# A change to a kernel

A Trainium2 kernel in Tile. Each change is traced through the code before it is run; then its result is given, and at the end why.

## The inputs

From the reference program:

~~~python
D_MODEL = 1024
BATCH = 1
SEQ = 512
DEPTH = 2
N_MIXERS = 2
SB_HEADS = 16
SB_HEAD_DIM = D_MODEL // SB_HEADS
Q_BLOCK = 128
D_RNN = (D_MODEL * 5) // 4
LRU_BLOCKS = 10
LRU_BLOCK_W = D_RNN // LRU_BLOCKS
CONV_W = 4
LRU_C = 8.0
D_FF = ((8 * D_MODEL // 3 + 127) // 128) * 128
N_SUB = 3
MACARON_W = 0.5
EPS = 1e-6
N_SB_LAYERS = (DEPTH + 1) // 2
N_LRU_LAYERS = DEPTH // 2
HEAD_DIM = 64
ROPE_THETA = 10000.0
RMS_EPS = 1e-6
N_BRANCH = 3
A_HEADS = 6
A_WIDTH = A_HEADS * HEAD_DIM
A_BLOCK = 256
A_TOPK = 3
A_QCHUNK = 32
B_HEADS = 6
B_WIDTH = B_HEADS * HEAD_DIM
B_KV_DIM = HEAD_DIM
B_TOPK = 256
B_IDX_HEADS = 4
B_IDX_DIM = HEAD_DIM
B_QCHUNK = 128
C_GROUPS = ((128, 1), (512, 4), (2048, 16))
C_SLOTS = 4
C_HEADS = C_SLOTS * len(C_GROUPS)
C_WIDTH = C_SLOTS * HEAD_DIM
C_BLOCK = 128
IN_WIDTH = sum(IN_SPLITS)
IN_OFFSETS = tuple(int(o) for o in np.cumsum(IN_SPLITS)[:-1])
_drawn_inputs = setup_inputs
def setup_inputs(seed=0):
    out = dict(first_inputs(seed))
    for name, value in second_inputs(seed + 1).items():
        if name != "x":
            out[name + "_2"] = value
    return out
def setup_inputs(seed=0):
    import zlib
    import numpy as np
    out = dict(_drawn_inputs(seed))
    spreads = {}
    factors = {'lru_b_r': 5.628, 'norm_g_2': 5.272, 'final_norm_g_2': 2.808}
    for name, (base, spread) in spreads.items():
        noise = np.random.default_rng([zlib.crc32(name.encode()), seed]).standard_normal(out[name].shape)
        drawn = base * np.exp(spread * noise) if base else spread * noise
        out[name] = jnp.asarray(drawn.astype(out[name].dtype))
    for name, factor in factors.items():
        out[name] = (out[name] * factor).astype(out[name].dtype)
    return out
~~~

## The kernel

This version passes the check below. Parts that the changes do not touch are left out, as marked.

~~~python
import contextlib
import heapq
import numpy as np
import concourse.bass as bass
from concourse import mybir
import concourse._compat as _compat
def _warn_once_fixed(msg, *args, **kwargs):
    pass
_compat.warn_once_per_call_stack = _warn_once_fixed
_compat.log.warn_once_per_call_stack = _warn_once_fixed
try:
    bass.log.warn_once_per_call_stack = _warn_once_fixed
# ... lines 13 to 18 left out
OP = mybir.AluOpType
S = 512
D = 1024
KD = 8
DFF = 2816
KF = 22
# ... lines 25 to 38 left out
    return np.concatenate([s + ROPE for s in starts])
def _each(br, *names):
    return [f"{n}{br}{m}" for m in range(KD) for n in names]
HYBRID_ORDER = (
    "idx vab aqk0 aqk1 ag0 aqk2 ag1 ag2 cv0 cqk00 cqk01 cg0 cg1 cv1 mg00 br00 mg01 br01 cqk10 mg02 br02 mg03 br03 "
# ... lines 44 to 52 stand in the diff
        gu = [("ffn_w_gu", (l, i), span(128 * f + (DFF if u else 0))) for f in range(KF) for u in (0, 1)]
        n = FIRST[l, i]
        jobs = [("first", gu[:n], KD)]
        jobs += [(f"gu{j}", [gu[j]], KD) for j in range(n, 2 * KF)]
        jobs += [(f"dn{m}", [("ffn_w_down", (l, i), span(128 * m))], KF) for m in range(KD)]
        segs.append((f"ffn{l}{i}", jobs, mods))
    def mod(l, s, j, a, b):
        return ((l, s, j), a, b)
    ffn(0, 0, [mod(0, 0, 2, 0.16, 0.28), mod(0, 1, 1, 0.28, 0.40), mod(0, 1, 0, 0.40, 0.52), mod(0, 1, 2, 0.52, 0.64),
               mod(0, 2, 1, 0.68, 0.78), mod(0, 2, 0, 0.78, 0.88), mod(0, 2, 2, 0.88, 0.98)])
# ... lines 63 to 66 left out
    jobs = [("first", [q(0), k(0), q(1), k(1)], KD)]
    for o in STICK_ORDER:
        n = int(o[-1])
        if o[0] == "v":
            jobs.append((o, [("sb_w_qkv", (0,), span(2 * D + 512 * n, 512))], KD))
        else:
            jobs.append((o, [q(n), k(n)], KD))
    for part, pairs in enumerate(STICK_PARTS):
        jobs += [(f"wo{part}{m}", [("sb_w_o", (0,), span(128 * m))], pairs) for m in range(KD)]
    segs.append(("sb", jobs, []))
# ... lines 77 to 97 left out
    for l in range(2):
        def w(cols):
            return ("w_in_2", (l,), cols)
        jobs = []
        ab = np.concatenate([span(O_AV, 384), span(O_BV, 64), span(O_IW, 4), np.full(60, -1)])
        jobs.append(("idx", [w(ropecols(O_BK, O_IK)), w(ropecols(O_IQ, O_IQ + 64)), w(ropecols(O_IQ + 128, O_IQ + 192))], KD))
        jobs.append(("vab", [w(ab)], KD))
# ... lines 105 to 116 left out
        for br, (name, kt) in enumerate((("w_br_a_2", 3), ("w_br_b_2", 3), ("w_br_c_2", 2))):
            for m in range(KD):
                todo[f"mg{br}{m}"] = [w(span(O_MG + D * br + 128 * m))], KD
                todo[f"br{br}{m}"] = [(name, (l,), span(128 * m))], kt
        for m in range(KD):
            todo[f"out{m}"] = [("w_out_2", (l,), span(128 * m))], KD
# ... lines 123 to 129 stand in the diff
    for name, jobs, _ in segs:
        for job in jobs:
# ... lines 132 to 138 stand in the diff
    return range(job[2]) if isinstance(job[2], int) else job[2]
def layout(segs):
    slots, chunk_span = [], []
    for name, jobs, mods in segs:
        a = len(slots)
        for job in jobs:
            for kt in rows_of(job):
                for arr, ix, cols in job[1]:
                    n = len(cols) // 128
                    assert len(slots) % n == 0, (name, job[0])
                    for j in range(n):
                        slots.append((arr, ix, kt, cols[128 * j:128 * j + 128]))
        chunk_span.append((a / 8, len(slots) / 8))
    while len(slots) % 8:
        slots.append(None)
    entries = []
    at = {}
    for (name, jobs, mods), (a, b) in zip(segs, chunk_span):
        for vec, f0, f1 in mods:
# ... lines 158 to 168 stand in the diff
    entries = entries[:n]
    out = np.zeros((len(entries), 128, 1024), np.float32)
    for i, e in enumerate(entries):
        if e[0] in ("mod", "col"):
            (l, s, j), kt = e[1], e[2]
            c0 = (s * 3 + j) * D
            m = arrays["mod_w"][l]
            if e[0] == "mod":
                out[i] = m[128 * kt:128 * kt + 128, c0:c0 + D]
            else:
                m = m[:, c0 + 128 * kt:c0 + 128 * kt + 128]
                out[i] = m.reshape(KD, 128, 128).transpose(1, 0, 2).reshape(128, 1024)
            continue
        for j, t in enumerate(e[1]):
            if t is None:
                continue
            arr, ix, kt, cols = t
# ... lines 186 to 189 left out
            keep = cols >= 0
            n_ = int(keep.sum())
            if n_ and (cols[:n_] == cols[0] + np.arange(n_)).all():
# ... lines 193 to 203 left out
def pack_vecs(a):
    cols = [a["c"].reshape(-1), a["mod_b"].reshape(-1), a["norm_g"].reshape(-1), a["final_norm_g"].reshape(-1),
# ... lines 206 to 208 left out
def constants():
    p = np.arange(128)[:, None]
    j = np.arange(128)[None, :]
    ident = np.eye(128, dtype=np.float32)
# ... lines 213 to 217 left out
    rc = np.cos(ang[:, f]).T.astype(np.float32)
    rs = (np.sin(ang[:, f]).T * sign).astype(np.float32)
# ... lines 220 to 227 left out
    return {
        "k_ident": ident,
# ... lines 230 to 233 left out
CONST_SHAPES = {"k_ident": (128, 128), "k_rope": (128, 1024), "k_mask": (128, 1152), "k_stick": (128, 512)}
class Gen:
    def __init__(self, it):
        self.it = it
        self.done = False
class Kern:
# ... lines 240 to 246 stand in the diff
    def __init__(self, tc, io, upto=None):
        self.tc, self.nc, self.io = tc, tc.nc, io
        self.upto = upto
        self.vt = 0.0
# ... lines 251 to 255 left out
    def spawn(self, it, delay=0.0):
        g = Gen(it)
        if delay <= 0:
            self.step(g)
        else:
            self.seq += 1
            heapq.heappush(self.heap, (self.vt + delay, self.seq, g))
        return g
# ... lines 264 to 271 left out
    def pump(self):
        while self.heap and self.heap[0][0] <= self.vt:
            _, _, g = heapq.heappop(self.heap)
            self.step(g)
    def drain(self, cond=lambda: False):
        while self.heap and not cond():
            self.vt = max(self.vt, self.heap[0][0])
            _, _, g = heapq.heappop(self.heap)
            self.step(g)
    def need(self, cond):
        self.pump()
        if not cond():
            self.drain(cond)
        assert cond()
    def name(self, base):
        self.uid += 1
        return f"{base}_{self.uid}"
    def t(self, base="t", cols=512, dt=F32):
        return self.arena.tile([128, cols], dt, name=self.name(base), tag="t", bufs=self.NSLOT)
    def wide(self):
        return self.arena.tile([128, 1664], F32R, name=self.name("wide"), tag="wide", bufs=4)
    def tiny(self, base="s", cols=16, dt=F32):
        return self.small.tile([128, cols], dt, name=self.name(base), tag="s", bufs=40)
    def bank(self, tag):
        self.need(lambda: self.live[tag] < self.BANKS[tag])
        self.live[tag] += 1
        return self.psum.tile([128, 512], F32, name=self.name(tag), tag=tag, bufs=self.BANKS[tag])
    def get(self, tag):
        me = object()
        line = self.lines[tag]
        line.append(me)
        while line[0] is not me or self.live[tag] >= self.BANKS[tag]:
            yield 0.2
        line.pop(0)
        return self.bank(tag)
    def rel(self, tag, n=1):
        self.live[tag] -= n
    def mm(self, out, lhsT, rhs, start, stop, cost=None):
        if cost is None:
            n = 1
            for x in rhs.shape[1:]:
                n *= x
            cost = max(0.119, n * 0.00042)
            if lhsT.dtype == F32:
                cost = max(0.23, n * 0.00168)
        self.nc.tensor.matmul(out, lhsT, rhs, start=start, stop=stop, skip_group_check=True)
        self.vt += cost
    def transpose(self, out, in_):
        self.nc.tensor.transpose(out, in_, self.ident[:in_.shape[0], :in_.shape[0]])
        self.vt += 0.119
    def split(self, src, base="h", engine=None):
        h = self.t(base + "H", dt=F32R)
        self.nc.scalar.copy(h, src)
        l = self.t(base + "L", dt=F32R)
        (engine or self.nc.vector).tensor_tensor(l, src, h.bitcast(F32), OP.subtract)
        return h, l
    def stream_init(self, entries):
        self.entries = entries
        self.e_dma = 0
        self.e_conv = 0
        self.raws = {}
        self.parts = {}
# ... lines 334 to 340 stand in the diff
        self.pool_low = 0.0
        self.pool_credit = 0.0
    def stream_dma(self):
# ... lines 344 to 353 stand in the diff
                self.in_ring += 1
            else:
                break
            self.raws[self.e_dma] = raw
            self.e_dma += 1
    def stream_step(self):
# ... lines 360 to 375 stand in the diff
                    nc.vector.scalar_tensor_tensor(a, w, c, a, OP.mult, OP.add)
            if kt == KD - 1:
                self.full.add(vec)
# ... lines 379 to 399 stand in the diff
                self.pool_credit += self.pool_low
                eng = nc.vector
                if self.pool_credit >= 1.0:
                    self.pool_credit -= 1.0
                    eng = nc.gpsimd
# ... lines 405 to 427 stand in the diff
                nc.vector.tensor_scalar(a, w, c, None, OP.mult)
# ... lines 429 to 434 stand in the diff
    def take(self, n):
        c, o = divmod(self.slot, 4)
        self.ahead(c)
        self.parts.pop(c - 1, None)
        self.slot += n
        h, l = self.parts[c]
        return h[:, 128 * o:128 * (o + n)], l[:, 128 * o:128 * (o + n)]
    def job(self, name):
        j = self.jobs.pop(0)
        assert j[0] == name, (j[0], name)
        return j
    def proj(self, name, mov, tags=("mm",) * 4):
        job = self.job(name)
        n = len(job[1])
        rows = list(rows_of(job))
        ps = [self.bank(tags[j]) for j in range(n)]
        for i, kt in enumerate(rows):
            xh, xl = mov(kt)
            for j in range(n):
                wh, wl = self.take(1)
                self.mm(ps[j], wh, xh, i == 0, False)
                self.mm(ps[j], wh, xl, False, False)
                self.mm(ps[j], wl, xh, False, i == len(rows) - 1)
                self.pump()
        return ps
    def proj_tok(self, name, stat, banks):
        job = self.job(name)
        n = len(job[1][0][2])
        for kt in range(KD):
            wh, wl = self.take(n // 128)
            for b in range(4):
                out, first = banks[b]
# ... lines 467 to 471 left out
    def mod_end(self, vec, ps, m=0):
        l, s, j = vec
        nc = self.nc
        if vec not in self.mods:
            self.mods[vec] = self.modp.tile([128, 8], F32, name=self.name("mod"), tag="mod", bufs=10)
        n = ps.shape[1]
        out = self.mods[vec][:, m:m + n]
        nc.vector.tensor_tensor(out, ps, self.vec("mod_b", 8 * (9 * l + 3 * s + j) + m, n), OP.add)
        if j == 1:
            nc.vector.scalar_tensor_tensor(out, out, 1.0, self.vec("norm_g", 8 * (3 * l + s) + m, n), OP.add, OP.mult)
        elif j == 2:
            nc.vector.tensor_scalar(out, out, 1.0, 1.0 if s == 1 else 0.5, OP.add, OP.mult)
    def mod_vec(self, vec):
        ps = self.bank("T")
        a = self.acc.pop(vec)
        for m in range(KD):
            self.mm(ps[:, m:m + 1], a[m // 4][:, 128 * (m % 4):128 * (m % 4) + 128], self.ones[:, 0:1], m == 0, True)
        self.mod_end(vec, ps[:, 0:8])
        self.rel("T")
    def vec(self, name, a=0, n=None):
        o, w = VECS[name]
        return self.vecs[:, o + a:o + a + (w - a if n is None else n)]
    def square(self, m):
        nc = self.nc
        for key in range(2 if self.twice else 1):
            q = self.t("sq" if m == 0 else "sqt")
            if key:
                nc.scalar.activation(q, self.x[m], AF.Square, scale=self.vec("final_norm_g", m, 1))
            elif m == KD - 1 or self.quick:
                nc.scalar.activation(q, self.x[m], AF.Square)
            else:
                nc.gpsimd.tensor_tensor(q, self.x[m], self.x[m], OP.mult)
# ... lines 504 to 510 stand in the diff
    def rsqrt(self, v):
        nc = self.nc
        i = self.tiny("ri", 4, I32)
        nc.vector.tensor_scalar(i, v.bitcast(I32), 1, None, OP.logical_shift_right)
        y = self.tiny("ry", 4)
        nc.vector.tensor_scalar(y.bitcast(I32), i, -1.0, float(0x5F3759DF), OP.mult, OP.add)
        t = self.tiny("rt", 4)
        for _ in range(3):
            nc.vector.tensor_tensor(t, y, y, OP.mult)
            nc.vector.scalar_tensor_tensor(t, t, -0.5, v, OP.mult, OP.mult)
            nc.vector.scalar_tensor_tensor(y, t, 1.5, y, OP.add, OP.mult)
        return y
    def spread(self, y, tag):
        d = self.t("diag")
        for b in range(4):
            self.nc.vector.tensor_scalar(d[:, 128 * b:128 * b + 128], self.ident, y[:, b:b + 1], None, OP.mult)
        ps = self.bank(tag)
        return d, ps
    def spread_mm(self, d, ps):
        for b in range(4):
            self.mm(ps[:, 128 * b:128 * b + 128], self.ones, d[:, 128 * b:128 * b + 128], b == 0, True)
    def mean_eps(self, st):
        v = self.tiny("v", 4)
        self.nc.vector.tensor_scalar(v, st, 1.0 / D, 1e-6, OP.mult, OP.add)
        return v
    def stats(self, tag="z"):
        nc = self.nc
        st = self.bank(tag)
        n = 2 if self.twice else 1
        for key in range(n):
# ... lines 541 to 546 left out
        if self.twice:
# ... lines 548 to 550 left out
            nc.vector.tensor_scalar(v, v, 1e-6, None, OP.add)
            y = self.rsqrt(v)
            nc.vector.tensor_tensor(y, y, ys[0], OP.mult)
            ys.append(y)
        return st, ys
    def last_norm(self):
        nc = self.nc
        st, (y,) = self.stats()
        self.rel("z")
        d, bc = self.spread(y, "o")
        self.spread_mm(d, bc)
        g = self.vec("final_norm_g_2")
        for m in range(KD):
            o = self.t("out")
            nc.vector.scalar_tensor_tensor(o, self.x[m], g[:, m:m + 1], bc, OP.mult, OP.mult)
            nc.sync.dma_start(self.io["out"][m], o)
        self.rel("o")
    def h_high(self, kt, gs, shift, bc):
        nc = self.nc
        t = self.t("ht")
        nc.vector.scalar_tensor_tensor(t, self.x[kt], gs[:, kt:kt + 1], bc, OP.mult, OP.mult)
        h = self.t("hH", dt=F32R)
        l = self.t("hL", dt=F32R)
        s = shift[:, kt:kt + 1]
# ... lines 575 to 667 stand in the diff
        g = self.gain[:, m:m + 1]
        h = self.t("gH", dt=F32R)
        l = self.t("gL", dt=F32R)
        nc.scalar.activation(h, self.x[m], AF.Identity, scale=g)
        nc.vector.scalar_tensor_tensor(l, self.x[m], g, h.bitcast(F32), OP.mult, OP.subtract)
        self.hnext.append((h, l))
        if self.save:
            d = self.dram.tile([128, 512], F32, name=self.name("xd"), tag="xd", bufs=2 * KD)
            nc.sync.dma_start(d, self.x[m])
            self.xd.append(d)
    def begin(self, l, s, tags):
        nc = self.nc
        scale, shift = self.mods[l, s, 1], self.mods[l, s, 0]
        hu, self.hnext, self.gain = self.hnext, [], None
        self.h = []
        job = self.job("first")
# ... lines 684 to 690 stand in the diff
            self.rel("o")
            d, bc = self.spread(self.rsqrt(v), "o")
            yield self.CHAIN[1]
            self.spread_mm(d, bc)
            self.inv = self.t("inv")
            nc.scalar.copy(self.inv, bc)
            yield self.CHAIN[2]
            low = None
            for kt in range(KD):
                nxt = self.h_high(kt, scale, shift, bc)
                if low:
                    low()
                low = nxt
                if kt == KD - 1:
                    low()
                    self.rel("o")
                yield 1.3
        with self.tc.manual_schedule():
            g = self.spawn(factors())
            ps = [self.bank(tags[j]) for j in range(n)]
            for kt in range(KD):
                xh, xl = hu[kt]
                for j in range(n):
                    wh, wl = self.take(1)
                    self.mm(ps[j], wh, xh, kt == 0, False)
                    self.mm(ps[j], wh, xl, False, False)
# ... lines 717 to 732 stand in the diff
        nc = self.nc
        s = 2 * i
# ... lines 735 to 757 stand in the diff
            yield 0.8
            lo = low[f] if f < 12 else self.t("aL", dt=F32R)
# ... lines 760 to 783 stand in the diff
            self.need(lambda: kt in act)
            return act[kt]
        gate = self.mod_of((l, s, 2))
        if i == 0:
            self.gain = self.mod_of((l, 1, 1))
        else:
            self.gain = self.mod_of((1, 0, 1)) if l == 0 else self.fgain
        for m in range(KD):
            ps, = self.proj(f"dn{m}", mov)
            nc.vector.scalar_tensor_tensor(self.x[m], ps, gate[:, m:m + 1], self.x[m], OP.mult, OP.add)
            self.rel("mm")
            self.whole(m)
            self.mods_done()
    def mod_of(self, vec):
        if vec not in self.mods:
            self.mod_vec(vec)
        return self.mods[vec]
    def mods_done(self):
        for vec in list(self.full):
            self.mod_of(vec)
        self.full.clear()
# ... lines 805 to 825 left out
    def join(self, out, ps, e, view=lambda ap: (ap, ap)):
# ... lines 827 to 864 left out
        ps = yield from self.get("o")
        pt = self.pt.pop(head)
        for kt in range(4):
# ... lines 868 to 870 left out
    def stick(self):
# ... lines 872 to 909 left out
        def qk_evac(p, qp, kp, late=(None, None), tag="mm"):
# ... lines 911 to 920 left out
        def unit(pk):
# ... lines 922 to 945 left out
            T = yield from self.get("T")
# ... lines 947 to 974 left out
        ps, late = self.begin(0, 1, ("z", "z", "mm", "mm"))
        self.spawn(qk_evac(0, *ps[:2], late[:2], "z"))
        self.spawn(qk_evac(1, *ps[2:], late[2:]))
        self.spawn(driver())
        self.pool_low = 0.5
        for name in STICK_ORDER:
            n = int(name[-1])
            if name[0] == "v":
                banks = [self.bank("mm") for _ in range(4)]
                self.proj_tok(name, stat, [(b, True) for b in banks])
                self.spawn(v_evac(n, banks))
            else:
                qp, kp = self.proj(name, self.hmov)
                self.spawn(qk_evac(n, qp, kp))
        self.h = None
        gate = self.mod_of((0, 1, 2))
        split = {}
        def mov(kt):
            self.need(lambda: kt in O)
            if kt not in split:
                split[kt] = self.split(O[kt], "o")
            return split[kt]
# ... lines 997 to 1002 stand in the diff
                self.rel("mm")
# ... lines 1004 to 1010 stand in the diff
        lam = self.vec("lam")
        t = [self.const.tile([128, KR], F32, name=f"lru{i}") for i in range(6)]
        nc.scalar.activation(t[0], lam, AF.Abs)
        nc.scalar.activation(t[0], t[0], AF.Exp, scale=-1.0)
        nc.scalar.activation(t[0], t[0], AF.Ln, bias=1.0)
        nc.vector.tensor_scalar(t[1], lam, -1.0, 0.0, OP.mult, OP.max)
        nc.vector.tensor_tensor(t[1], t[1], t[0], OP.add)
        nc.vector.tensor_scalar(t[2], t[1], 0.5 * 8.0, None, OP.mult)
        nc.vector.tensor_scalar(t[3], t[2], -1.0, None, OP.mult)
        nc.vector.tensor_scalar(t[4], self.vec("b_r"), 0.5, None, OP.mult)
        nc.vector.tensor_scalar(t[5], self.vec("b_i"), 0.5, None, OP.mult)
        self.sp4, self.nsp4, self.hbr, self.hbi = t[2:]
    def lru(self):
# ... lines 1024 to 1026 left out
        def conv(n, ps, late=None, tag="mm"):
            x = xc[n] = self.t("xc")
            if late is not None:
                t = self.t("xt")
                nc.vector.tensor_tensor(t, ps, self.inv, OP.mult)
                self.rel(tag)
                yield 0.6
                nc.scalar.activation(t, t, AF.Identity, bias=late)
# ... lines 1035 to 1094 left out
        ps, late = self.begin(1, 1, tags)
        for n in range(4):
            self.spawn(conv(n, ps[n], late[n], tags[n]))
        late = []
        for name in [j[0] for j in self.jobs]:
# ... lines 1100 to 1118 left out
            else:
# ... lines 1120 to 1123 left out
                def mov(kt):
                    self.need(lambda: kt in y)
                    return y[kt]
# ... lines 1127 to 1138 left out
    def rope(self, ps, view=None):
# ... lines 1140 to 1158 left out
    def softmax(self, pk, key, mask, store=None, normal=True):
        nc = self.nc
        z = (yield from self.get("z"))
        T = self.t("T")
# ... lines 1163 to 1166 left out
        for i, (head, b, ks) in enumerate(pk):
# ... lines 1168 to 1170 left out
            at = (mx[:, i:i + 1], sm[:, i:i + 1]) if store is None else store(head, b)
# ... lines 1172 to 1183 left out
        for i, (c, w, at) in enumerate(segs):
# ... lines 1185 to 1192 left out
        ps = (yield from self.get("T"))
# ... lines 1194 to 1196 left out
    def hybrid(self, l):
# ... lines 1198 to 1202 left out
        inv = {}
        self.pool_low = 0.5
# ... lines 1205 to 1208 left out
        waiting, queue = list(PAIRS), []
# ... lines 1210 to 1220 left out
        def factors():
            st, ys = self.stats(tag="o")
            self.rel("o")
            y = ys[-1]
            d, bc = self.spread(y, "o")
            self.spread_mm(d, bc)
            inv["row"] = self.t("inv")
            nc.scalar.copy(inv["row"], bc)
            nc.vector.tensor_tensor(self.rc, self.rc, bc, OP.mult)
            nc.vector.tensor_tensor(self.rs, self.rs, bc, OP.mult)
            self.rel("o")
            if self.twice:
                d, bc = self.spread(ys[0], "o")
                self.spread_mm(d, bc)
                inv["x"] = self.t("inv")
                nc.scalar.copy(inv["x"], bc)
                self.rel("o")
            self.twice = False
            yd = self.dram.tile([4, 128], F32, name=self.name("yd"), tag="yd", bufs=2)
            y2 = self.iwp.tile([128, 12], F32, name=self.name("y2"), tag="y2", bufs=2)
            nc.vector.tensor_copy(y2[:, 0:4], y)
            nc.vector.tensor_scalar(y2[:, 8:12], y, 1.0 / 16.0, None, OP.mult)
            nc.sync.dma_start(yd.rearrange("b p -> p b"), y2[:, 0:4])
            nc.sync.dma_start(y2[:, 4:8], yd.rearrange("a (i r) -> (a i) r", r=4))
            inv["token"], inv["dilated"], inv["sixteenth"] = y2[:, 0:4], y2[:, 4:8], y2[:, 8:12]
# ... lines 1246 to 1276 left out
        def pair_evac(kind, j, qp, kp, view=None):
# ... lines 1278 to 1280 left out
            while waiting[0] != f"{kind}{j}":
# ... lines 1282 to 1288 left out
            waiting.pop(0)
# ... lines 1290 to 1303 left out
        def choose():
            for b in (1, 2, 3):
                w = 128 * (b + 1)
                acc = self.t("pick")
# ... lines 1308 to 1507 left out
        ps = self.proj("idx", self.hmov)
# ... lines 1509 to 1557 left out
        for name in HYBRID_ORDER[2:]:
            kind, p = name.rstrip("0123456789"), [int(c) for c in name if c.isdigit()]
            if kind in ("aqk", "bq", "cqk"):
                key, j = ("AB"[kind == "bq"], p[0]) if kind != "cqk" else (f"C{p[0]}", p[1])
# ... lines 1562 to 1565 left out
            elif name == "cv0":
                banks = [self.bank("mm") for _ in range(2)]
                cols = [banks[b // 2][:, 256 * (b % 2):256 * (b % 2) + 256] for b in range(4)]
# ... lines 1569 to 1591 left out
        def mov(kt):
            self.need(lambda: type(merged[kt]) is tuple)
            return merged[kt]
# ... lines 1595 to 1610 left out
    def run(self):
        tc, nc = self.tc, self.nc
        with contextlib.ExitStack() as es:
            ent = es.enter_context
            self.const = ent(tc.tile_pool(name="const", bufs=1))
            self.modp = ent(tc.tile_pool(name="modp", bufs=1))
            self.small = ent(tc.tile_pool(name="small", bufs=1))
            self.iwp = ent(tc.tile_pool(name="iwp", bufs=1))
            self.wpool = ent(tc.tile_pool(name="wpool", bufs=1))
            self.arena = ent(tc.tile_pool(name="arena", bufs=1))
            self.psum = ent(tc.tile_pool(name="psum", bufs=1, space=bass.MemoryType.PSUM))
            self.dram = ent(tc.tile_pool(name="dram", bufs=1, space=bass.MemoryType.DRAM))
            self.body()
    def body(self):
# ... lines 1625 to 1627 left out
        self.segs = {n: list(j) for n, j, _ in segs}
        self.late = first_slots(segs)
        self.mods = {}
        self.twice = False
        self.quick = False
        self.sq = {}
        self.gain, self.save, self.hnext, self.xd = None, False, [], []
        self.vecs = self.const.tile([128, NVEC], F32, name="vecs")
# ... lines 1636 to 1642 stand in the diff
                    nc.sync.dma_start(self.io["out"][m], self.x[m])
                return True
        for l in range(2):
            for i in range(2):
                self.jobs = self.segs[f"ffn{l}{i}"]
                if (l, i) == (1, 1):
                    self.twice = self.save = True
                    self.fgain = self.modp.tile([128, 8], F32, name="gain")
                    nc.vector.tensor_tensor(self.fgain, self.vec("final_norm_g"), self.vec("norm_g_2", 0, 8), OP.mult)
# ... lines 1652 to 1656 left out
                if l == 0:
                    self.jobs = self.segs["sb"]
                    self.stick()
                else:
                    self.lru_consts()
                    self.jobs = self.segs["lru"]
                    self.lru()
                if shown("sb" if l == 0 else "lru"):
# ... lines 1665 to 1672 left out
def kernel(**inputs):
# ... lines 1674 to 1684 left out
    io = {n: nc.dram_tensor(n, v.shape, mybir.dt.from_np(v.dtype), kind="ExternalInput").ap() for n, v in arrays.items()}
    io["out"] = nc.dram_tensor("out", (KD, 128, S), F32, kind="ExternalOutput").ap()
# ... lines 1687 to 1691 left out
~~~

## The check

Each version is built for the chip and then run in the instruction-level simulator with its race detector on. The run must end, and the outputs must be finite and agree with the reference within bounds. A version can fail by a data race, a semaphore race, a deadlock, NaN or inf, wrong values, a read of memory that it has not written, or a refusal by the build. The simulator fills memory that was never written with NaN and refuses most reads of bytes that still belong to an earlier tile. Tile gives a tile its slot at its first write; tiles of one tag take their slots in the order in which the code first writes them, while other ready work may be reordered; a deadlock over slots is found when the kernel is built.

## Change 1, to the kernel above

~~~diff
--- before.py
+++ after.py
@@ -44,9 +44,10 @@
     "cqk11 mg04 br04 bq0 mg05 br05 cqk20 mg06 br06 bq1 cqk21 mg07 br07 bq2 bg0 bg1 bg2").split()
 HYBRID_ORDER += _each(2, "mg") + _each(2, "br") + _each(1, "mg") + _each(1, "br") + [f"out{m}" for m in range(KD)]
 PAIRS = "A0 A1 A2 C00 C01 C10 C11 B0 C20 C21 B1 B2".split()
-FIRST = {(0, 0): 6, (0, 1): 3, (1, 0): 3, (1, 1): 3}
+FIRST = {(0, 0): 6, (0, 1): 4, (1, 0): 4, (1, 1): 4}
 STICK_ORDER = "v0 qk2 qk3 qk4 qk5 v1 qk6 qk7".split()
 STICK_PARTS = range(0, 6), range(6, 8)
+START = "c0 w0 c1 w1 c2 c3 w2 c4 w3 c5 c6 w4 c7 w5 m0 m1 w6 m2 m3 m4 w7 m5 m6 m7"
 def segments():
     segs = []
     def ffn(l, i, mods):
@@ -123,7 +124,7 @@
         jobs = jobs[:2] + [(n,) + todo[n] for n in HYBRID_ORDER[2:]]
         segs.append((f"hy{l}", jobs, []))
     return segs
-LATE = {"sb": (0, 1), "ffn01": (0, 2), "ffn10": (1, 0), "lru": (1, 1), "ffn11": (1, 2)}
+LATE = {"ffn00": (0, 0), "sb": (0, 1), "ffn01": (0, 2), "ffn10": (1, 0), "lru": (1, 1), "ffn11": (1, 2)}
 def first_slots(segs):
     out = {}
     slot = 0
@@ -132,7 +133,9 @@
             for kt in rows_of(job):
                 for j, (_, _, cols) in enumerate(job[1]):
                     if name in LATE and job[0] == "first":
-                        out[slot] = (LATE[name], kt, j, len(job[1]))
+                        out[slot] = (LATE[name], kt, j)
+                    elif name == "ffn00" and job[0] in ("gu6", "gu7"):
+                        out[slot] = ((0, 0), kt, int(job[0][2:]))
                     slot += len(cols) // 128
     return out
 def rows_of(job):
@@ -158,11 +161,16 @@
             for kt in range(KD):
                 c = int(a + (b - a) * (f0 + (f1 - f0) * (kt + 0.5) / KD))
                 at.setdefault(c, []).append(("mod", vec, kt))
+    for e in START.split():
+        kt = int(e[1:])
+        if e[0] == "w":
+            entries.append(("w", slots[8 * kt:8 * kt + 8]))
+        else:
+            entries.append(("col", (0, 0, 1), kt) if e[0] == "c" else ("mod", (0, 0, 0), kt))
+    n = sum(e[0] == "w" for e in START.split())
     for c in range(len(slots) // 8):
-        for kt in range(KD):
-            if c == FIRST[0, 0] * kt // 8:
-                entries += [("col", (0, 0, j), kt) for j in (1, 0)]
-        entries.append(("w", slots[8 * c:8 * c + 8]))
+        if c >= n:
+            entries.append(("w", slots[8 * c:8 * c + 8]))
         entries += at.get(c, [])
     return entries
 def pack(entries, arrays, n=None):
@@ -240,7 +248,8 @@
     NSLOT = 76
     RAW = 4
     PAIRS_IN = 3
-    CHAIN = 2.6, 4.0, 1.0
+    KEEP = 8
+    CHAIN = 3.4,3.0,1.0
     PACE = {"S": 3.5, "A": 7.0, "B": 8.0, "C0": 7.0, "C1": 7.0, "C2": 7.0}
     AHEAD = 4
     BANKS = {"mm": 4, "z": 2, "T": 1, "o": 1}
@@ -334,7 +343,7 @@
         self.slot = 0
         self.w_conv = 0
         self.acc = {}
-        self.cols, self.ncols = {}, 0
+        self.cols, self.ncols, self.n_w, self.kept = {}, 0, 0, []
         self.in_ring = 0
         self.full = set()
         self.wshift = {}
@@ -344,10 +353,16 @@
         nc = self.nc
         while self.e_dma < len(self.entries):
             src = self.io["ws"][self.e_dma]
-            if self.entries[self.e_dma][0] == "col":
+            e = self.entries[self.e_dma]
+            if e[0] == "col" or e[0] == "w" and self.n_w < self.KEEP:
                 raw = [self.t("col"), self.t("col")]
+                self.n_w += e[0] == "w"
                 for j in range(2):
                     nc.sync.dma_start(raw[j], src[:, 512 * j:512 * j + 512])
+                if e[0] == "col":
+                    x = self.t("x")
+                    nc.sync.dma_start(x, self.io["xT"][e[2]])
+                    self.x.append(x)
             elif self.in_ring < self.RAW:
                 raw = self.wpool.tile([128, 1024], F32, name=self.name("raw"), tag="raw", bufs=self.RAW)
                 nc.sync.dma_start(raw, src)
@@ -360,16 +375,18 @@
         self.stream_dma()
         e = self.entries[self.e_conv]
         raw = self.raws.pop(self.e_conv)
-        if e[0] != "col":
+        if type(raw) is not list:
             self.in_ring -= 1
+            raw = [raw[:, 0:512], raw[:, 512:1024]]
+        elif e[0] == "w":
+            self.kept.append((4 * self.w_conv, raw))
         nc = self.nc
         if e[0] == "mod":
             vec, kt = e[1], e[2]
             if kt == 0:
                 self.acc[vec] = [self.t("acc"), self.t("acc")]
             c = self.cact[:, kt:kt + 1]
-            for j, a in enumerate(self.acc[vec]):
-                w = raw[:, 512 * j:512 * j + 512]
+            for w, a in zip(raw, self.acc[vec]):
                 if kt == 0:
                     nc.vector.tensor_scalar(a, w, c, None, OP.mult)
                 else:
@@ -379,21 +396,17 @@
         elif e[0] == "col":
             vec, m = e[1], e[2]
             c = self.cact
-            for j in range(2):
-                if vec[2] == 0:
-                    for kt in range(4):
-                        w = raw[j][:, 128 * kt:128 * kt + 128]
-                        nc.scalar.activation(w, w, AF.Identity, scale=c[:, 4 * j + kt:4 * j + kt + 1])
-                else:
-                    r = raw[j].rearrange("p (k c) -> p k c", k=4)
-                    cj = c[:, 4 * j:4 * j + 4]
-                    cj = bass.AP(tensor=cj.tensor, offset=cj.offset, ap=[list(cj.ap[0]), list(cj.ap[1]), [0, 128]])
-                    nc.vector.tensor_tensor(r, r, cj, OP.mult)
-            self.cols[vec[2], m] = raw
+            for kt in range(4):
+                w = raw[1][:, 128 * kt:128 * kt + 128]
+                nc.scalar.activation(w, w, AF.Identity, scale=c[:, 4 + kt:5 + kt])
+            r = raw[0].rearrange("p (k c) -> p k c", k=4)
+            c = bass.AP(tensor=c.tensor, offset=c.offset, ap=[list(c.ap[0]), [list(c.ap[1])[0], 4], [0, 128]])
+            nc.vector.tensor_tensor(r, r, c, OP.mult)
+            self.cols[m] = raw
             self.ncols += 1
         else:
             for j in range(2):
-                w = raw[:, 512 * j:512 * j + 512]
+                w = raw[j]
                 h = self.wpool.tile([128, 512], F32R, name=self.name("wh"), tag="wh", bufs=self.AHEAD + 1)
                 l = self.wpool.tile([128, 512], F32R, name=self.name("wl"), tag="wl", bufs=self.AHEAD + 1)
                 self.nc.scalar.copy(h, w)
@@ -405,23 +418,24 @@
                 eng.tensor_tensor(l, w, h.bitcast(F32), OP.subtract)
                 self.parts[self.w_conv] = (h, l)
                 self.w_conv += 1
-            self.shifts(raw, 4 * self.w_conv - 8)
+                if 4 * self.w_conv > 8 * self.KEEP:
+                    self.shifts(w, 4 * self.w_conv - 4)
         self.e_conv += 1
         self.stream_dma()
     def shifts(self, raw, slot):
         nc = self.nc
         o = 0
-        while o < 8:
+        while o < 4:
             if slot + o not in self.late:
                 o += 1
                 continue
-            at, kt, j, n = self.late[slot + o]
+            at, kt, j = self.late[slot + o]
             e = o + 1
-            while e < 8 and self.late.get(slot + e, (0, None))[:2] == (at, kt):
+            while e < 4 and self.late.get(slot + e) == (at, kt, j + e - o) and (j + e - o) % 4:
                 e += 1
-            if at not in self.wshift:
-                self.wshift[at] = self.t("wshift", 128 * n)
-            a = self.wshift[at][:, 128 * j:128 * (j + e - o)]
+            if (at, j // 4) not in self.wshift:
+                self.wshift[at, j // 4] = self.t("wshift")
+            a = self.wshift[at, j // 4][:, 128 * (j % 4):128 * (j % 4 + e - o)]
             c = self.mods[at + (0,)][:, kt:kt + 1]
             w = raw[:, 128 * o:128 * e]
             if kt == 0:
@@ -429,6 +443,17 @@
             else:
                 nc.vector.scalar_tensor_tensor(a, w, c, a, OP.mult, OP.add)
             o = e
+    def shift_cols(self, at, n):
+        cols = self.bank("T")
+        for j in range(n):
+            w = self.wshift[at, j // 4][:, 128 * (j % 4):128 * (j % 4) + 128]
+            self.mm(cols[:, j:j + 1], w, self.ones[:, 0:1], j == 0, True)
+        for j in range(0, n, 4):
+            self.wshift.pop((at, j // 4))
+        late = self.tiny("late", n)
+        self.nc.scalar.copy(late, cols[:, 0:n])
+        self.rel("T")
+        return [late[:, j:j + 1] for j in range(n)]
     def ahead(self, c):
         while self.w_conv < c + 1 + self.AHEAD and self.e_conv < len(self.entries):
             self.stream_step()
@@ -504,7 +529,7 @@
             if m == 0:
                 self.sq[key] = q
             else:
-                (nc.vector if m == KD - 1 else nc.gpsimd).tensor_tensor(self.sq[key], self.sq[key], q, OP.add)
+                (nc.vector if m == KD - 1 or self.quick and m in (5,6) else nc.gpsimd).tensor_tensor(self.sq[key], self.sq[key], q, OP.add)
     def colsum(self, ps, col, tile, first):
         for b in range(4):
             self.mm(ps[:, col + b:col + b + 1], tile[:, 128 * b:128 * b + 128], self.ones[:, 0:1], first and b == 0, True)
@@ -575,93 +600,98 @@
         nc.scalar.activation(h, t, AF.Identity, bias=s)
         self.h.append((h, l))
         return lambda: nc.vector.scalar_tensor_tensor(l, t, s, h.bitcast(F32), OP.add, OP.subtract)
-    def h_tiles(self, gs, shift, bc):
-        self.h = []
-        low = None
-        for kt in range(KD):
-            nxt = self.h_high(kt, gs, shift, bc)
-            if low:
-                low()
-            low = nxt
-        low()
-    def load_first(self):
+    def start(self, tags):
         nc = self.nc
         nc.sync.dma_start(self.vecs, self.io["vecs"])
+        nc.sync.dma_start(self.ident, self.io["k_ident"])
         self.x = []
-        for m in range(KD):
-            x = self.t("x")
-            nc.sync.dma_start(x, self.io["xT"][m])
-            self.x.append(x)
-        nc.sync.dma_start(self.ident, self.io["k_ident"])
         self.stream_dma()
         nc.gpsimd.memset(self.ones, 1.0)
         nc.scalar.activation(self.cact, self.vec("c"), AF.Silu)
-    def first_norm(self):
-        nc = self.nc
-        st = self.bank("z")
         self.pool_low = 1.0
-        for j in range(2):
-            self.mods[0, 0, j] = self.modp.tile([128, 8], F32, name=self.name("mod"), tag="mod", bufs=10)
+        gs = self.mods[0, 0, 1] = self.modp.tile([128, 8], F32, name=self.name("mod"), tag="mod", bufs=10)
+        ps = self.bank("T")
+        hu, acc, late = [], [], []
         def products(m):
-            while self.ncols < 2 * min(m + 1, KD):
+            while self.ncols < min(m + 1, KD):
                 self.stream_step()
         def adds(m):
             if m < KD:
-                for j in (1, 0):
-                    a, b = self.cols[j, m]
-                    nc.gpsimd.tensor_tensor(a, a, b, OP.add)
+                a, b = self.cols[m]
+                nc.gpsimd.tensor_tensor(a, a, b, OP.add)
         def reduces(m):
             if m < KD:
-                for j in (1, 0):
-                    a, _ = self.cols[j, m]
-                    s = self.cols[j, m] = self.t("acc", 128)
-                    nc.vector.tensor_reduce(s, a.rearrange("p (k c) -> p c k", k=4), mybir.AxisListType.X, OP.add)
-        acc = None
-        for m in range(KD):
+                a, _ = self.cols[m]
+                s = self.cols[m] = self.t("acc", 128)
+                nc.vector.tensor_reduce(s, a.rearrange("p (k c) -> p c k", k=4), mybir.AxisListType.X, OP.add)
+        def tile(m):
+            self.mm(ps[:, m:m + 1], self.cols.pop(m), self.ones[:, 0:1], m == 0, True)
+            self.mod_end((0, 0, 1), ps[:, m:m + 1], m)
+            h = self.t("gH", dt=F32R)
+            l = self.t("gL", dt=F32R)
+            g = gs[:, m:m + 1]
+            nc.scalar.activation(h, self.x[m], AF.Identity, scale=g)
+            nc.vector.scalar_tensor_tensor(l, self.x[m], g, h.bitcast(F32), OP.mult, OP.subtract)
+            hu.append((h, l))
             q = self.t("sq")
             nc.scalar.activation(q, self.x[m], AF.Square)
-            if acc is None:
-                acc = q
+            if acc:
+                nc.vector.tensor_tensor(acc[0], acc[0], q, OP.add)
             else:
-                nc.vector.tensor_tensor(acc, acc, q, OP.add)
-        self.colsum(st, 0, acc, True)
+                acc.append(q)
+        def mov(kt):
+            if len(hu) < min(kt + 2, KD):
+                tile(kt + 1)
+                adds(kt + 2)
+                products(kt + 3)
+                reduces(kt + 2)
+            elif kt == KD - 1 and acc:
+                self.rel("T")
+                g = self.spawn(factors())
+            return hu[kt]
+        def factors():
+            st = self.bank("o")
+            self.colsum(st, 0, acc.pop(), True)
+            v = self.mean_eps(st[:, 0:4])
+            self.rel("o")
+            d, bc = self.spread(self.rsqrt(v), "o")
+            yield 2.0
+            self.spread_mm(d, bc)
+            self.inv = self.t("inv")
+            nc.scalar.copy(self.inv, bc)
+            self.rel("o")
+            vec = (0, 0, 0)
+            while vec not in self.full:
+                yield 0.2
+            self.full.discard(vec)
+            shift = self.mod_of(vec)
+            low = None
+            for kt in range(KD):
+                nxt = self.h_high(kt, gs, shift, self.inv)
+                if low:
+                    low()
+                low = nxt
+                yield 1.3
+            low()
+            for slot, raw in self.kept:
+                for j in range(2):
+                    self.shifts(raw[j], slot + 4 * j)
+                    yield 0.7
+            self.kept = []
+            late.extend(self.shift_cols((0, 0), 8))
         products(0)
         adds(0)
-        d, bc = self.spread(self.rsqrt(self.mean_eps(st[:, 0:4])), "o")
-        self.spread_mm(d, bc)
-        self.rel("z")
-        self.h = []
-        ps = self.bank("T")
-        gs, shift = self.mods[0, 0, 1], self.mods[0, 0, 0]
-        def tile(m):
-            for j in (1, 0):
-                at = 8 * (1 - j) + m
-                self.mm(ps[:, at:at + 1], self.cols.pop((j, m)), self.ones[:, 0:1], at == 0, True)
-            for j in (1, 0):
-                at = 8 * (1 - j) + m
-                self.mod_end((0, 0, j), ps[:, at:at + 1], m)
-            return self.h_high(m, gs, shift, bc)
         reduces(0)
         products(1)
         adds(1)
-        low = tile(0)
+        tile(0)
         products(2)
-        low()
         reduces(1)
-        def mov(kt):
-            if len(self.h) < min(kt + 2, KD):
-                low = tile(kt + 1)
-                adds(kt + 2)
-                products(kt + 3)
-                low()
-                reduces(kt + 2)
-            return self.h[kt]
-        def end():
-            self.pool_low = 0.0
-            self.rel("T")
-            self.rel("o")
-            self.hmov, self.h_end = self.hmov_all, lambda: None
-        self.hmov, self.h_end = mov, end
+        self.h = []
+        return self.proj("first", mov, tags), hu, late
+    def h_of(self, kt):
+        self.need(lambda: len(self.h) > kt)
+        return self.h[kt]
     def whole(self, m):
         nc = self.nc
         self.square(m)
@@ -684,7 +714,7 @@
         n = len(job[1])
         self.pool_low = 1.0
         def factors():
-            yield self.CHAIN[0]
+            yield self.CHAIN[0] if (l, s) != (0, 2) else 7.0
             st = self.bank("o")
             self.colsum(st, 0, self.sq.pop(0), True)
             v = self.mean_eps(st[:, 0:4])
@@ -717,16 +747,10 @@
                     self.mm(ps[j], wl, xh, False, kt == KD - 1)
                     self.pump()
                 if kt == 5:
-                    cols = self.bank("T")
-                    w = self.wshift.pop((l, s))
-                    for j in range(n):
-                        self.mm(cols[:, j:j + 1], w[:, 128 * j:128 * j + 128], self.ones[:, 0:1], j == 0, True)
-                    late = self.tiny("late", n)
-                    nc.scalar.copy(late, cols[:, 0:n])
-                    self.rel("T")
+                    late = self.shift_cols((l, s), n)
             self.need(lambda: g.done)
         self.pool_low = 0.0
-        return ps, [late[:, j:j + 1] for j in range(n)]
+        return ps, late
     def hmov_all(self, kt):
         return self.h[kt]
     def ffn(self, l, i):
@@ -735,23 +759,29 @@
         act = {}
         wide = [self.wide() for _ in range(4)]
         low = [wide[f // 3][:, 512 * (f % 3):512 * (f % 3) + 512] for f in range(12)]
-        def evac(f, g, u, lg, lu, tags=("mm", "mm")):
+        def evac(f, g, u, lg=None, lu=None, tags=("mm", "mm")):
             sg = self.t("sg")
+            a = self.t("a")
             if lg is None:
                 nc.scalar.activation(sg, g, AF.Silu)
-            else:
-                nc.vector.tensor_tensor(sg, g, self.inv, OP.mult)
-                yield 0.5
-                nc.scalar.activation(sg, sg, AF.Silu, bias=lg)
-            yield 0.7
-            a = self.t("a")
-            if lu is None:
+                yield 0.7
                 nc.vector.tensor_tensor(a, sg, u, OP.mult)
             else:
+                if tags[0]:
+                    nc.vector.tensor_tensor(sg, g, self.inv, OP.mult)
+                else:
+                    sg = g
                 nc.vector.tensor_tensor(a, u, self.inv, OP.mult)
-                nc.vector.scalar_tensor_tensor(a, a, lu, sg, OP.add, OP.mult)
             for tag in tags:
-                self.rel(tag)
+                if tag:
+                    self.rel(tag)
+            if lg is not None:
+                yield 0.5
+                while lg() is None:
+                    yield 0.3
+                nc.scalar.activation(sg, sg, AF.Silu, bias=lg())
+                yield 0.7
+                nc.vector.scalar_tensor_tensor(a, a, lu(), sg, OP.add, OP.mult)
             yield 0.8
             h = self.t("aH", dt=F32R)
             nc.scalar.copy(h, a)
@@ -760,24 +790,30 @@
             nc.vector.tensor_tensor(lo, a, h.bitcast(F32), OP.subtract)
             act[f] = (h, lo)
         n = FIRST[l, i]
-        tags = ("mm", "mm", "mm", "mm", "z", "z")[:n]
+        tags = ("z", "z", "mm", "mm", "mm", "mm")[:n]
         if (l, i) == (0, 0):
             with self.tc.manual_schedule():
-                self.load_first()
-                self.first_norm()
-                ps = self.proj("first", self.hmov, tags)
-                self.h_end()
-            late = [None] * n
+                ps, hu, cols = self.start(tags)
+                late = [lambda j=j: cols[j] if cols else None for j in range(n + 2)]
+                for f in range(3):
+                    self.spawn(evac(f, ps[2 * f], ps[2 * f + 1], late[2 * f], late[2 * f + 1], tags[2 * f:2 * f + 2]))
+                g, = self.proj("gu6", lambda kt: hu[kt], ("o",))
+                sg = self.t("sg")
+                nc.vector.tensor_tensor(sg, g, self.inv, OP.mult)
+                self.rel("o")
+                u, = self.proj("gu7", lambda kt: hu[kt])
+                self.spawn(evac(3, sg, u, late[6], late[7], (None, "mm")))
+                del hu[:]
+            n = 8
         else:
             ps, late = self.begin(l, s, tags)
-        for f in range(n // 2):
-            self.spawn(evac(f, ps[2 * f], ps[2 * f + 1], late[2 * f], late[2 * f + 1], tags[2 * f:2 * f + 2]))
-        g, lg = (ps[-1], late[-1]) if n % 2 else (None, None)
+            for f in range(n // 2):
+                self.spawn(evac(f, ps[2 * f], ps[2 * f + 1], *[lambda c=c: c for c in late[2 * f:2 * f + 2]], tags[2 * f:2 * f + 2]))
         for j in range(n, 2 * KF):
-            ps, = self.proj(f"gu{j}", self.hmov)
+            ps, = self.proj(f"gu{j}", self.h_of)
             if j % 2:
-                self.spawn(evac(j // 2, g, ps, lg, None))
-            g, lg = ps, None
+                self.spawn(evac(j // 2, g, ps))
+            g = ps
             self.mods_done()
         self.h = None
         def mov(kt):
@@ -997,6 +1033,8 @@
         self.quick = True
         self.gain = self.mod_of((0, 2, 1))
         for part in range(len(STICK_PARTS)):
+            if part:
+                self.pool_low = 0.0
             for m in range(KD):
                 ps, = self.proj(f"wo{part}{m}", mov)
                 nc.vector.scalar_tensor_tensor(self.x[m], ps, gate[:, m:m + 1], self.x[m], OP.mult, OP.add)
@@ -1004,7 +1042,6 @@
                 if part == len(STICK_PARTS) - 1:
                     self.whole(m)
         self.quick = False
-        self.pool_low = 0.0
         self.drain()
     def lru_consts(self):
         nc = self.nc
@@ -1636,7 +1673,7 @@
         self.ident = self.const.tile([128, 128], F32, name="ident")
         self.ones = self.const.tile([128, 128], F32, name="ones")
         self.cact = self.const.tile([128, 8], F32, name="cact")
-        self.hmov, self.h_end = self.hmov_all, lambda: None
+        self.hmov = self.hmov_all
         def shown(name):
             if self.upto == name:
                 for m in range(KD):
~~~

### Trace

1. The diff in order.
 - `FIRST`: 4 gate/up columns for the later ffns, 6 for ffn00. `START` fixes the order of the first 24 stream entries.
 - `LATE` gains ffn00. `first_slots` values drop the count and add gu6 and gu7 as columns 6 and 7.
 - `layout`: "col" entries only for (0,0,1); (0,0,0) becomes "mod" entries m0..m7.
 - `KEEP = 8`; a new `CHAIN`; `kept`, `n_w`.
 - `stream_dma`: the first 8 weight chunks go to pairs of tag "t" tiles, and x tiles load beside the col tiles.
 - `stream_step`: raw becomes a pair of halves; the col products are split between ScalarE and VectorE.
 - `shifts`: works by half chunk, with 512-column `wshift` tiles keyed (at, j // 4). `shift_cols` is new, on bank "T".
 - `square`: two adds move to VectorE.
 - `start` replaces `load_first` and `first_norm`; `h_of` is new.
 - `begin`: a 7.0 delay for (0,2), and a call of `shift_cols`.
 - `ffn`: `evac` waits on lambdas; gu6 uses bank "o"; gu8 and later use `h_of`.
 - `stick`: `pool_low` is cleared earlier. `body`: `h_end` goes.

2. Slots and chunks. "first" has 6 columns times 8 rows, slots 0..47; gu6 is 48..55 and gu7 56..63. That is 64 slots, 8 chunks, matching KEEP = 8 and the eight w entries in `START`. The remaining loop appends w entries from `c >= n` = 8 on, but `entries += at.get(c, [])` for every c, so no mod is lost below 8; ffn00 has 352 + 176 = 528 slots, 66 chunks, and its first mod falls at 66 * 0.1675, chunk 11.

3. Are the shift sums right? `kept` stores `4 * self.w_conv` before the increments: 0, 8, .., 56. For slots 0..3 the run is j = 0..3, columns 0:512. For slots 4..7 it is j = 4,5 at kt 0 (second tile, 0:256), then kt 1, j = 0,1. Slot 48 gives j = 6, kt 0, which writes 256:384 by `tensor_scalar`; slot 56 gives j = 7, 384:512. Every column starts with its kt 0 write. Streaming shifts apply only where `4 * self.w_conv > 64`, from slot 64 on, with argument `4 * self.w_conv - 4`. No chunk is counted twice. `shift_cols` makes 8 columns, and the lambdas index up to n + 1 = 7.

4. Tag "t" under 76 slots. The first DMA run takes c0..c7 (16 + 8 x) and w0..w6 (14), which is 38; m4 stops it on the ring of 4. Near gu7: x 8, kept 16, hu 16, h up to 16, sg and a 7, inv 1, wshift or acc 2, ht 1 or 2. That is about 68, below 76, and hu dies after gu7. No deadlock from this tag shows.

5. PSUM. z 2 and mm 4 hold "first"; T holds the eight gain columns and is released at `elif kt == KD - 1 and acc`. `factors` takes o for the sums, releases it, takes it for the broadcast, and releases it after the copy to `self.inv`. Is that before gu6 asks for o? The spawn is at kt = 7 before its six groups of three matmuls. A matmul costs 512 * 0.00042 = 0.21504, a group 0.64512. The yield of 2.0 ends at the fourth group, still inside "first". So `self.inv` exists and o is free; the bank question closes.

6. Can `while vec not in self.full` miss its vector because `mods_done` cleared it? m7 stands after w7, so it is converted when `ahead(12)` asks for w_conv 17, at gu6's first take (slot 48). The poll of 0.2 picks it up at the pump after gu6's first group. `mods_done` first runs after gu8. `self.full.discard(vec)` comes first. No hang.

7. Is each h tile whole when `h_of` hands it out? `h_of` tests `len(self.h) > kt`. `h_high` does `self.h.append((h, l))` after writing only h; l is written by the returned lambda. In `factors`, `low()` for kt runs one yield of 1.3 later, in the next trip, and for kt = 7 after the last yield. In `begin`, `self.need(lambda: g.done)` covers this; for ffn00 nothing waits for `g.done`.

8. Timing by group. Number gu6's groups 1..8, gu7's 9..16, gu8's 17..24. Trip 0 of h_high runs in the pump after group 1, and `mod_of` adds its cost before the next yield. The body of `step` is left out. `spawn` pushes at `self.vt + delay`, and taking `step` to do likewise, a yield of 1.3 needs three groups, since two give 1.29024. So trip k runs after group 1 + 3k: trip 5 after 16, trip 6 after 19, trip 7 after 22. `low()` of 7 comes after group 25, in gu9.

9. gu8 reads tile kt just before group 17 + kt.
 - kt 0..4: l was written by group 16. Good.
 - kt 5: before group 22; l5 written after 19. Good.
 - kt 6: before group 23; l6 written in trip 7, after 22. Good.
 - kt 7: before group 24; `len(self.h)` is 8 since group 22, so `need` passes without draining. l7 is written only after group 25.
 So `self.mm(ps[j], wh, xl, False, False)` of gu8, kt 7, is traced before any write of that hL tile.

10. Could something advance `vt` in between and save it? `stream_step` adds nothing. The evacs of f 0..3 issue no matmul. `bank("mm")` for gu7 and gu8 finds free banks, since evac releases its tags in its first step, so no drain occurs. `mods_done` runs only after gu8. Nothing closes the gap. The dependencies Tile tracks follow traced order, so the later write would wait for this read, not the reverse.

11. Remaining places. The products' AP takes 4 scalars with step 0 over 128, on an SBUF pair in VectorE. `self.cols[m]` is raw, then the reduced tile, then popped in `tile`. gu6's `sg` is written before `rel("o")`. The evac with tag None leaves one "t" tile without any access; no fault follows from that by itself. Later ffns use z,z,mm,mm with an even n, and `begin` returns complete h tiles.

12. Weighing. The sums, slots and banks close. The one open access is hL of kt 7 in gu8, read before its only write, so the bytes are unwritten or an earlier tile's. It rests on the `vt + delay` rule for yields; with times counted from the scheduled moment, trips would finish near group 18 and the read would be safe. The likelier outcome is a refused or NaN-filled read of an unwritten tile.

Verdict before the run: it reads memory that it has not written, or goes out of bounds (chance of passing: 22 in 100).

### Result

The version read memory that it had not written, or went out of bounds.

~~~text
RuntimeError: Attempt to read data for sbuf tensor hL_191_778 (id: 186) accessed memory that's potentially conflicting with
  - sq_56_207 (line 299, 
~~~

## Trying a fix

Steps 7 and 9 found this: `hL_191_778` is likely tile 7's low half, read by gu8's `wh, xl` matmul before `low()`; its slot still counts as `sq_56_207`'s. The message is cut after line 299. `self.h` must list only finished pairs, so `h_of` can wait.

~~~diff
--- before.py
+++ after.py
@@ -599,6 +599,8 @@
         s = shift[:, kt:kt + 1]
         nc.scalar.activation(h, t, AF.Identity, bias=s)
-        self.h.append((h, l))
-        return lambda: nc.vector.scalar_tensor_tensor(l, t, s, h.bitcast(F32), OP.add, OP.subtract)
+        def low():
+            nc.vector.scalar_tensor_tensor(l, t, s, h.bitcast(F32), OP.add, OP.subtract)
+            self.h.append((h, l))
+        return low
     def start(self, tags):
         nc = self.nc
~~~

`len(self.h)` now counts tiles whose halves are both written, in the same order, so gu8's kt 7 makes `need` drain until `low()` has run. `begin` still gets eight tiles before `g.done`. The drain moves `vt` by about one yield, which shifts later generators a little but holds no extra bank. The risk is a fault in the later ffn00 work that the first one hid, such as slots of tag "t" or the unused `sg`. Chance of passing: 77 in 100.

The patched version passed the check.

The run confirms that the fault is gone and that no second one shows; the patched version was not run on a chip. The message names an hL tile but not its kt: kt 7 rests on the left-out body of `step`. The patch cures the fault by making the wait follow the low write, and it keeps the change and its overlap. "moves `vt` by about one yield": on the trace's count it is about half, 1.3 - 0.64512. No other printed list is appended before both halves are written.

## Why change 1 failed

A matmul traced before the write of its operand gets no dependency on that write; the later write is ordered behind the read instead. So a wait in the generating code has to prove both parts written. Before the change, `begin`'s wait for `g.done` gave that proof for the later ffns, and in ffn00's start each `low()` ran before `mov` returned the tile.

The rule that refuses it is the checker's, which refuses most reads of bytes that still belong to an earlier tile, as the message states for this one. A chip would be harmed too (not run): by the code's order the matmul takes stale bytes as the low part, and the later write comes too late for it.

The trace in hindsight. The forecast was right. Steps 7 to 9 decided it. Step 8 rested on the left-out body of `step`; the result fits its guess but does not print it, nor the kt. Step 12, "trips would finish near group 18", leaves out the 8 * 0.23 = 1.84 that `mod_vec` adds in trip 0; on that alternative the last `low()` falls near group 15. That side remark did not carry the verdict. No second fault was named, and none showed. The repair leaves the sums, banks and slots of steps 2 to 6 alone, and the patched version passes.

To carry over. When a reader of tiles waits by a test on a list's length, check that every part of the listed item is written before the read that follows the test is traced, the last item included.
